# A change to a kernel

A Trainium2 kernel in Tile for eight cores. Each change is traced through the code before it is run; then its result is given, and at the end why.

## The inputs

From the reference program:

~~~python
D_MODEL = 1024
BATCH = 1
SEQ = 1024
DEPTH = 1
CHUNK = 64
Q_BLOCK = 128
HEAD_DIM = 64
FOX_HEADS = 8
SB_HEADS = 8
FOX_WIDTH = FOX_HEADS * HEAD_DIM
SB_WIDTH = SB_HEADS * HEAD_DIM
MIX_WIDTH = FOX_WIDTH + SB_WIDTH
IN_SPLITS = (FOX_WIDTH, FOX_WIDTH, FOX_WIDTH, FOX_WIDTH, FOX_HEADS,
             SB_WIDTH, SB_WIDTH, SB_WIDTH, SB_WIDTH)
IN_WIDTH = 4 * FOX_WIDTH + FOX_HEADS + 4 * SB_WIDTH
DEEPNORM_ALPHA = (2.0 * DEPTH) ** 0.25
DEEPNORM_BETA = (8.0 * DEPTH) ** -0.25
LN_EPS = 1e-5
kernel_name = "hybrid_fox_stickbreaking_deepnorm_adaln"
_drawn_inputs = setup_float32
def setup_float32(seed: int = 0) -> dict:
    key = jax.random.key(0)
    ks = jax.random.split(key, 16)
    x = jax.random.normal(ks[0], (BATCH, SEQ, D_MODEL), jnp.float32)
    c = jax.random.normal(ks[1], (BATCH, D_MODEL), jnp.float32)
    w_ada = jax.random.normal(ks[2], (DEPTH, D_MODEL, 3 * D_MODEL), jnp.float32) * (0.5 * D_MODEL ** -0.5)
    b_ada = 0.02 * jax.random.normal(ks[3], (DEPTH, 3 * D_MODEL), jnp.float32)
    col_scale = []
    for idx, w in enumerate(IN_SPLITS):
        is_value = idx in (2, 6)
        col_scale.append(jnp.full((w,), DEEPNORM_BETA if is_value else 1.0, jnp.float32))
    col_scale = jnp.concatenate(col_scale)
    w_in = jax.random.normal(ks[4], (DEPTH, D_MODEL, IN_WIDTH), jnp.float32) * (D_MODEL ** -0.5) * col_scale
    b_f = 2.0 + 0.5 * jax.random.normal(ks[5], (DEPTH, FOX_HEADS), jnp.float32)
    w_out = jax.random.normal(ks[6], (DEPTH, MIX_WIDTH, D_MODEL), jnp.float32) * (MIX_WIDTH ** -0.5) * DEEPNORM_BETA
    ln_g = 1.0 + 0.02 * jax.random.normal(ks[7], (DEPTH, D_MODEL), jnp.float32)
    ln_b = 0.02 * jax.random.normal(ks[8], (DEPTH, D_MODEL), jnp.float32)
    return {"x": x, "c": c, "w_ada": w_ada, "b_ada": b_ada, "w_in": w_in, "b_f": b_f,
            "w_out": w_out, "ln_g": ln_g, "ln_b": ln_b}
def setup_float32(seed=0):
    import zlib
    import numpy as np
    out = dict(_drawn_inputs(seed))
    spreads = {}
    factors = {'b_ada': 8.0, 'b_f': 64.0, 'ln_g': 8.19, 'ln_b': 8.56}
    for name, (base, spread) in spreads.items():
        noise = np.random.default_rng([zlib.crc32(name.encode()), seed]).standard_normal(out[name].shape)
        drawn = base * np.exp(spread * noise) if base else spread * noise
        out[name] = __import__('jax').numpy.asarray(drawn.astype(out[name].dtype))
    for name, factor in factors.items():
        out[name] = (out[name] * factor).astype(out[name].dtype)
    return out
def setup_inputs():
    return {k: jnp.asarray(v).astype(jnp.bfloat16) for k, v in setup_float32(0).items()}
~~~

## The kernel

This version passes the check below. Lines that stand in the diff are not repeated here, as marked.

~~~python
import contextlib
from concourse import mybir
import concourse.bass as bass
from concourse import dve_ops
from concourse.masks import make_identity
F32 = mybir.dt.float32
BF = mybir.dt.bfloat16
AF = mybir.ActivationFunctionType
ALU = mybir.AluOpType
ALPHA = 2.0 ** 0.25
EPS = 1e-5
NEG = -1e30
GROUPS = [list(range(8))]
PIECES = [(0, 512), (512, 768), (768, 1024)]
def input_shard_spec():
    cores = ("core_a", "core_b", "hbm")
    return {"c": (None, cores), "w_ada": (None, cores, None)}
def kernel(tc, ins, outs):
    nc = tc.nc
    ET = mybir.EngineType
# ... lines 21 to 27 stand in the diff
        _body(tc, nc, ins, outs[0], pid, sb, pa, pb, pc, es)
def _body(tc, nc, ins, out, pid, sb, pa, pb, pc, es):
    x, c, w_ada, b_ada = ins["x"], ins["c"], ins["w_ada"], ins["b_ada"]
    w_in, b_f, w_out = ins["w_in"], ins["b_f"], ins["w_out"]
    ln_g, ln_b = ins["ln_g"], ins["ln_b"]
    V, A, G, PE, SP = nc.vector, nc.scalar, nc.gpsimd, nc.tensor, nc.sync
# ... lines 34 to 40 stand in the diff
        return pc.tile([128, 512], dt, name=name, tag="C")
    def after(ins_, on):
        tc.add_manual_dep(ins_.ins, on.ins.name,
                          mybir.DependencyInfo(mybir.DependencyClass.Sync, mybir.DependencyReason.DATA), reason="queue order")
    def mm(out_, lhsT, rhs, start, stop=True, skip=False, **kw):
        return PE.matmul(out_, lhsT=lhsT, rhs=rhs, start=start, stop=stop, skip_group_check=skip, **kw)
    ccol = T([128, 1], BF, "ccol")
    A.dma_start(out=ccol[:], in_=c[0:1, :].rearrange("o p -> p o"))
    bada = T([24, 128], BF, "bada")
    A.dma_start(out=bada[:], in_=b_ada[0].rearrange("(t p) -> t p", p=128))
    xm = T([128, 1024], BF, "xm")
    for i in range(2):
        SP.dma_start(out=xm[:, i * 512:(i + 1) * 512], in_=x[0, bass.ds(pid * 128, 128), i * 512:(i + 1) * 512])
    wa = T([128, 3072], BF, "wa")
    SP.dma_start(out=wa[:, 0:2048], in_=w_ada[0, :, 0:2048])
    W = T([128, 8, 513], BF, "W")
    goff = {0: (0, 2056), 1: (512, 2568), 2: (1536, 3592), 3: (1024, 3080)}
    def loadw(g):
        return [SP.dma_start(
            out=W[:, :, g * 128 + s * 64: g * 128 + (s + 1) * 64],
            in_=w_in[0, :, bass.ds(pid * 64 + goff[g][s], 64)].rearrange("(t p) c -> p t c", p=128)) for s in range(2)]
# ... lines 62 to 98 stand in the diff
    tpc = PC("tpc", BF)
    PE.transpose(tpc[:, 0:24], bada[:], idb[0:24, 0:24])
# ... lines 101 to 144 stand in the diff
    SP.dma_start(out=bfc[:], in_=b_f[0:1, bass.ds(pid, 1)].to_broadcast([128, 1]))
    SP.dma_start(out=wa[:, 2048:3072], in_=w_ada[0, :, 2048:3072])
    loadw(2)
    wo = T([128, 8, 1024], BF, "wo")
# ... lines 149 to 245 stand in the diff
    for b in range(3):
# ... lines 247 to 304 stand in the diff
    def gmm(h, ts):
        if ts[0] == 0:
            gp[h] = PC(f"gp{h}")
# ... lines 308 to 327 stand in the diff
            if zdiag:
                mm(zp[:, 0:128], idh[a][64:128, :], mh2[a][64:128, :], False, skip=True)
        Lt = T([128, n2], BF, f"L_{h}_{j}")
        L[(h, j)] = Lt
        A.activation(Lt[:], zp[:, 0:n2], AF.Softplus)
        s0 = -3.0e38 if kc == 0 else mcol[:, i, 0:1]
        V.custom_op(dve_ops.TENSOR_TENSOR_REDUCE_ADD_MAX, out=junk[kc][:, 0:n1], in0=sp[:, 0:n1], in1=nfb[:, kc * 512:kc * 512 + n1],
# ... lines 335 to 467 stand in the diff
        V.bn_aggr(mv2[:], st2[:])
# ... lines 469 to 478 stand in the diff
        V.tensor_scalar(ve[:], va[:], -1.0, EPS / (ALPHA * ALPHA), op0=ALU.mult, op1=ALU.add)
        rs2 = T([128, 1], F32, f"rs2{i}")
        G.tensor_tensor(rs2[:], ve[:], mh[:], op=ALU.pow)
        t1 = T([128, cw], F32, f"t1{i}")
# ... lines 483 to 522 stand in the diff
~~~

## The check

Each version is built for the chip and then run in the instruction-level simulator with its race detector on. The run must end, and the outputs must be finite and agree with the reference within bounds. A version can fail by a data race, a semaphore race, a deadlock, NaN or inf, wrong values, a read of memory that it has not written, or a refusal by the build. The simulator fills memory that was never written with NaN and refuses most reads of bytes that still belong to an earlier tile. Tile gives a tile its slot at its first write; tiles of one tag take their slots in the order in which the code first writes them, while other ready work may be reordered; a deadlock over slots is found when the kernel is built.

## Change 1, to the kernel above

~~~diff
--- before.py
+++ after.py
@@ -21,7 +21,7 @@
     pid = nc.sync.partition_id()
     with contextlib.ExitStack() as es:
         sb = es.enter_context(tc.sbuf_pool(name="sb", bufs=1))
-        pa = es.enter_context(tc.psum_pool(name="pa", bufs=4))
+        pa = es.enter_context(tc.psum_pool(name="pa", bufs=2))
         pb = es.enter_context(tc.psum_pool(name="pb", bufs=3))
         pc = es.enter_context(tc.psum_pool(name="pc", bufs=1))
         es.enter_context(tc.manual_schedule(engines={ET.PE, ET.Activation, ET.DVE, ET.SP, ET.Pool}))
@@ -34,7 +34,7 @@
     def T(shape, dt, name):
         return sb.tile(shape, dt, name=name)
     def PA(name, dt=F32):
-        return pa.tile([128, 512], dt, name=name, tag="A")
+        return pa.tile([128, 2, 512], dt, name=name, tag="A")
     def PB(name, dt=F32):
         return pb.tile([128, 512], dt, name=name, tag="B")
     def PC(name, dt=F32):
@@ -62,37 +62,33 @@
     loadw(3)
     SP.dma_start(out=W[:, :, 512:513], in_=w_in[0, :, bass.ds(pid + 2048, 1)].rearrange("(t p) c -> p t c", p=128))
     loadw(0)
+    pieces = []
+    for i, (a0, a1) in enumerate(PIECES):
+        R = (a1 - a0) // 8
+        nt = 128 // R
+        pieces.append(dict(i=i, a0=a0, a1=a1, w=a1 - a0, h=a0 // 512, nj=a1 // 128, R=R, nt=nt, cw=1024 // nt,
+                           Y=T([128, a1 - a0], BF, f"Y{i}"), ya=T([128, 8, R], BF, f"ya{i}"),
+                           gat=T([128, 8, 1024 // nt], BF, f"gat{i}")))
+    allcol = T([128, 8, 16], F32, "allcol")
+    allgate = T([128, 8, 8], F32, "allgate")
+    uT = [T([128, 8, 4, 128], BF, f"uT{h}") for h in range(2)]
+    bufs = [allcol, uT[0], uT[1], allgate] + [p["ya"] for p in pieces] + [p["gat"] for p in pieces]
     idb = T([128, 128], BF, "idb")
     G.memset(idb[:], 0.0)
     G.affine_select(idb[:], idb[:], pattern=[[-1, 128]], compare_op=ALU.not_equal, fill=1.0, base=0, channel_multiplier=1)
     mh = T([128, 1], F32, "mh")
     G.memset(mh[:], -0.5)
-    allcol = T([128, 8, 16], F32, "allcol")
-    allgate = T([128, 8, 8], F32, "allgate")
-    uT = [T([128, 8, 4, 128], BF, f"uT{h}") for h in range(2)]
-    cc = es.enter_context(contextlib.ExitStack())
-    cx = cc.enter_context(tc.collective(replica_groups=GROUPS, shared_outs=[allcol[:], uT[0][:], uT[1][:], allgate[:]], sems=4))
-    qf = T([128, 1024], BF, "qf")
-    kf = T([128, 1024], BF, "kf")
-    qs = T([128, 1024], BF, "qs")
-    ks = T([128, 1024], BF, "ks")
-    vf = T([128, 8, 64], BF, "vf")
-    vs = T([128, 8, 64], BF, "vs")
-    ML = T([128, 8, 128], BF, "ML")
+    cx = es.enter_context(tc.collective(replica_groups=GROUPS, shared_outs=[b_[:] for b_ in bufs], sems=len(bufs)))
+    def exchange(k, src, **pat):
+        n_ = cx.remote_dma_broadcast_einops(bufs[k][:] if k not in (1, 2) else bufs[k][:].rearrange("p r t s -> p r (t s)"),
+                                            src, remote_sem=cx.sems[k], **pat)
+        return lambda: cx.wait_inc(cx.sems[k], n_, acquire=[bufs[k][:]])
     wrm = T([128, 512], BF, "wrm")
     V.memset(wrm[:], 0.0)
-    V.memset(ML[:], 0.0)
-    V.memset(qf[64:128, :], 0.0)
-    V.memset(kf[64:128, :], 0.0)
-    V.memset(kf[96:98, :], 1.0)
-    V.memset(qs[0:64, :], 0.0)
-    V.memset(ks[0:64, :], 0.0)
-    ones64 = T([128, 64], BF, "ones64")
-    V.memset(ones64[:], 1.0)
-    ones1 = T([1, 128], BF, "ones1")
-    V.memset(ones1[:], 1.0)
-    selS = T([128, 8, 32], BF, "selS")
-    V.memset(selS[:], 1.0)
+    def warm(n, name):
+        d_ = PC(name)
+        for _ in range(n):
+            mm(d_[:], wrm[:, 0:128], wrm[:], True)
     th = T([128, 1], F32, "th")
     cs = T([128, 1], BF, "cs")
     A.activation(th[:], ccol[:], AF.Tanh, scale=0.5)
@@ -101,44 +97,41 @@
     V.scalar_tensor_tensor(cs[:], th[:], 1.0, ccol[:], op0=ALU.add, op1=ALU.mult)
     bT = T([128, 24], F32, "bT")
     V.tensor_copy(bT[:], tpc[:, 0:24])
-    def warm(n):
-        dump = PC(f"dump{n}")
-        for _ in range(n):
-            mm(dump[:], wrm[:, 0:128], wrm[:], True)
-    warm(2)
-    def rstd_of(var_ap, eps, name):
-        ve = T([128, 1], F32, name + "e")
-        rs = T([128, 1], F32, name + "r")
-        V.tensor_scalar(ve[:], var_ap, eps, None, op0=ALU.add)
-        G.tensor_tensor(rs[:], ve[:], mh[:], op=ALU.pow)
-        return rs
+    ones64 = T([128, 64], BF, "ones64")
+    G.memset(ones64[:], 1.0)
+    ones1 = T([1, 128], BF, "ones1")
+    G.memset(ones1[:], 1.0)
+    selS = T([128, 8, 32], BF, "selS")
+    G.memset(selS[:], 1.0)
     G.affine_select(selS[:], selS[:], pattern=[[1, 8], [-1, 32]], compare_op=ALU.is_gt, fill=0.0, base=0, channel_multiplier=0)
     st = T([128, 2, 6], F32, "st")
     mv = T([128, 2], F32, "mv")
     for i in range(2):
         V.bn_stats(st[:, i, :], xm[:, i * 512:(i + 1) * 512])
     V.bn_aggr(mv[:], st[:].rearrange("p a b -> p (a b)"))
-    rs1 = rstd_of(mv[:, 1:2], EPS, "rs1")
+    ve1 = T([128, 1], F32, "ve1")
+    rs1 = T([128, 1], F32, "rs1")
+    V.tensor_scalar(ve1[:], mv[:, 1:2], EPS, None, op0=ALU.add)
+    G.tensor_tensor(rs1[:], ve1[:], mh[:], op=ALU.pow)
+    pm = PC("pm")
+    for j in range(16):
+        mm(pm[:, j:j + 1], wa[:, j * 128:(j + 1) * 128], cs[:], True)
     nmr = T([128, 1], F32, "nmr")
     xn = T([128, 1024], BF, "xn")
     xnT = [T([128, 512], BF, f"xnT{h}") for h in range(2)]
     V.scalar_tensor_tensor(nmr[:], mv[:, 0:1], -1.0, rs1[:], op0=ALU.mult, op1=ALU.mult)
     A.activation(xn[:, 512:1024], xm[:, 512:1024], AF.Identity, bias=nmr[:, 0:1], scale=rs1[:, 0:1])
     V.tensor_scalar(xn[:, 0:512], xm[:, 0:512], mv[:, 0:1], rs1[:, 0:1], op0=ALU.subtract, op1=ALU.mult)
-    pm = PC("pm")
+    col = T([128, 24], F32, "col")
+    V.tensor_scalar(col[:, 0:16], pm[:, 0:16], 0.5, None, op0=ALU.mult)
+    rcv_col = exchange(0, col[:, 0:16], repeat="R p f -> S p R f")
+    rcv_u = []
     for h in range(2):
         tp = PB(f"tp{h}", BF)
         for t in range(4):
             PE.transpose(tp[:, t * 128:(t + 1) * 128], xn[:, (h * 4 + t) * 128:(h * 4 + t + 1) * 128], idb[:])
-        if h == 0:
-            for j in range(16):
-                mm(pm[:, j:j + 1], wa[:, j * 128:(j + 1) * 128], cs[:], True)
         last_ev = V.tensor_copy(xnT[h][:], tp[:])
-    col = T([128, 24], F32, "col")
-    V.tensor_scalar(col[:, 0:16], pm[:, 0:16], 0.5, None, op0=ALU.mult)
-    inc1 = cx.remote_dma_broadcast_einops(uT[0][:].rearrange("p r t s -> p r (t s)"), xnT[0][:], remote_sem=cx.sems[1], repeat="R p f -> S p R f")
-    inc = cx.remote_dma_broadcast_einops(allcol[:], col[:, 0:16], remote_sem=cx.sems[0], repeat="R p f -> S p R f")
-    inc2 = cx.remote_dma_broadcast_einops(uT[1][:].rearrange("p r t s -> p r (t s)"), xnT[1][:], remote_sem=cx.sems[2], repeat="R p f -> S p R f")
+        rcv_u.append(exchange(1 + h, xnT[h][:], repeat="R p f -> S p R f"))
     for ins_ in loadw(1):
         after(ins_, last_ev)
     bfc = T([128, 1], BF, "bfc")
@@ -149,97 +142,106 @@
     wv = w_out[0].rearrange("(s r d) c -> s d r c", s=2, d=64)
     for s in range(2):
         SP.dma_start(out=wo[s * 64:(s + 1) * 64, :, :], in_=wv[s])
-    xr, lng, lnb = [], {}, {}
-    for i, (q0, q1) in enumerate(PIECES):
-        R = (q1 - q0) // 8
-        nt = 128 // R
-        cw = 1024 // nt
-        t_ = T([128, cw], BF, f"xr{i}")
+    lng, lnb = {}, {}
+    for p in pieces:
+        i, R, nt, cw = p["i"], p["R"], p["nt"], p["cw"]
+        p["xr"] = T([128, cw], BF, f"xr{i}")
         for e in range(nt):
-            SP.dma_start(out=t_[e * R:(e + 1) * R, :], in_=x[0, bass.ds(pid * R + q0, R), e * cw:(e + 1) * cw])
-        xr.append(t_)
+            SP.dma_start(out=p["xr"][e * R:(e + 1) * R, :], in_=x[0, bass.ds(pid * R + p["a0"], R), e * cw:(e + 1) * cw])
         if R not in lng:
             lng[R] = T([128, cw], BF, f"lng{R}")
             lnb[R] = T([128, cw], BF, f"lnb{R}")
             for e in range(nt):
                 SP.dma_start(out=lng[R][e * R:(e + 1) * R, :], in_=ln_g[0:1, e * cw:(e + 1) * cw].to_broadcast([R, cw]))
                 SP.dma_start(out=lnb[R][e * R:(e + 1) * R, :], in_=ln_b[0:1, e * cw:(e + 1) * cw].to_broadcast([R, cw]))
-    G.affine_select(ks[0:32, :].rearrange("p (b k) -> p b k", b=8), ks[0:32, :].rearrange("p (b k) -> p b k", b=8),
-                    pattern=[[-1, 8], [0, 128]], compare_op=ALU.not_equal, fill=-1.0, base=0, channel_multiplier=1)
-    ctri = T([128, 128], F32, "ctri")
-    G.memset(ctri[:], 1.0)
-    G.affine_select(ctri[:], ctri[:], pattern=[[1, 128]], compare_op=ALU.is_ge, fill=0.0, base=0, channel_multiplier=-1)
-    onesf = T([128, 128], F32, "onesf")
-    G.memset(onesf[:], 1.0)
-    idh = [T([128, 128], BF, f"idh{a}") for a in range(2)]
-    mh2 = [T([128, 128], BF, f"mh2{a}") for a in range(2)]
-    for a in range(2):
-        G.memset(idh[a][:], 0.0)
-        G.memset(mh2[a][:], 0.0)
-        for s in range(2):
-            r = slice(s * 64, s * 64 + 64)
-            G.affine_select(idh[a][r, :], idh[a][r, :], pattern=[[-1, 128]], compare_op=ALU.not_equal, fill=1.0, base=a * 64, channel_multiplier=1)
-        G.affine_select(mh2[a][0:64, :], mh2[a][0:64, :], pattern=[[-1, 128]], compare_op=ALU.is_ge, fill=NEG, base=a * 64, channel_multiplier=1)
-        G.affine_select(mh2[a][64:128, :], mh2[a][64:128, :], pattern=[[1, 128]], compare_op=ALU.is_gt, fill=NEG, base=-a * 64, channel_multiplier=-1)
-    idn = T([128, 128], BF, "idn")
-    G.memset(idn[:], 0.0)
-    G.affine_select(idn[:], idn[:], pattern=[[-1, 128]], compare_op=ALU.not_equal, fill=-1.0, base=0, channel_multiplier=1)
-    mF = T([128, 128], BF, "mF")
-    mS = T([128, 128], BF, "mS")
-    G.memset(mF[:], 0.0)
-    G.memset(mS[:], 0.0)
-    G.affine_select(mF[:], mF[:], pattern=[[1, 128]], compare_op=ALU.is_ge, fill=NEG, base=0, channel_multiplier=-1)
-    G.affine_select(mS[:], mS[:], pattern=[[1, 128]], compare_op=ALU.is_gt, fill=NEG, base=0, channel_multiplier=-1)
-    ntri = T([128, 128], BF, "ntri")
-    G.memset(ntri[:], -1.0)
-    G.affine_select(ntri[:], ntri[:], pattern=[[-1, 128]], compare_op=ALU.is_ge, fill=0.0, base=0, channel_multiplier=1)
-    pairM = {}
-    for R in lng:
-        nt = 128 // R
-        pairM[R] = T([128, 128], F32, f"pairM{R}")
-        G.memset(pairM[R][:], 0.0)
-        for k in range(-(nt - 1), nt):
-            G.affine_select(pairM[R][:], pairM[R][:], pattern=[[-1, 128]], compare_op=ALU.not_equal, fill=1.0 / nt, base=k * R, channel_multiplier=1)
-    cx.wait_inc(cx.sems[0], inc, acquire=[allcol[:]])
-    cx.wait_inc(cx.sems[1], inc1, acquire=[uT[0][:]])
-    cx.wait_inc(cx.sems[2], inc2, acquire=[uT[1][:]])
+    rcv_col()
+    for r_ in rcv_u:
+        r_()
     msum = T([128, 16], F32, "msum")
     V.tensor_reduce(msum[:], allcol[:].rearrange("p r j -> p j r"), axis=mybir.AxisListType.X, op=ALU.add)
+    sc1 = T([128, 8], F32, "sc1")
+    V.scalar_tensor_tensor(sc1[:], msum[:, 8:16], 1.0, bT[:, 8:16], op0=ALU.add, op1=ALU.add)
     shT = T([128, 8], BF, "shT")
     V.tensor_tensor(shT[:], msum[:, 0:8], bT[:, 0:8], op=ALU.add)
-    sc1 = T([128, 8], F32, "sc1")
-    V.scalar_tensor_tensor(sc1[:], msum[:, 8:16], 1.0, bT[:, 8:16], op0=ALU.add, op1=ALU.add)
     Wm = T([128, 8, 513], BF, "Wm")
-    def scalew(lo, hi):
+    def scalew(eng, lo, hi):
         for t in range(8):
-            V.tensor_scalar(Wm[:, t, lo:hi], W[:, t, lo:hi], sc1[:, t:t + 1], None, op0=ALU.mult)
+            eng.tensor_scalar(Wm[:, t, lo:hi], W[:, t, lo:hi], sc1[:, t:t + 1], None, op0=ALU.mult)
     bias = T([128, 3], F32, "bias")
     def biasof(gk):
         bp = PC(f"bp{gk}")
         for t in range(8):
             mm(bp[:, 0:1], W[:, t, gk * 128:(gk + 1) * 128], shT[:, t:t + 1], t == 0, t == 7)
         V.tensor_copy(bias[:, gk:gk + 1], bp[:, 0:1])
-    warm(8)
+    warm(2, "warm0")
     vbp = PC("vbp")
     for t in range(8):
         mm(vbp[0:1, 0:129], shT[:, t:t + 1], W[:, t, 384:513], t == 0, t == 7)
+    scalew(V, 384, 513)
+    scalew(G, 0, 128)
     vb = T([1, 3, 129], BF, "vb")
-    for i in range(3):
-        V.tensor_copy(vb[:, i, :], vbp[0:1, 0:129])
-    scalew(384, 513)
-    scalew(0, 128)
+    V.tensor_copy(vb[:], vbp[0:1, 0:129].rearrange("p (o c) -> p o c", o=1).to_broadcast([1, 3, 129]))
     biasof(0)
     qs8 = T([128, 1], F32, "qs8")
     V.tensor_scalar(qs8[:], bias[:, 0:1], 0.125, None, op0=ALU.mult)
+    warm(6, "warm1")
+    qa = T([128, 1024], BF, "qa")
+    ka = T([128, 1024], BF, "ka")
+    qf = T([128, 1024], BF, "qf")
+    kf = T([128, 1024], BF, "kf")
+    qs = T([128, 1024], BF, "qs")
+    ks = T([128, 1024], BF, "ks")
+    vf = T([128, 8, 64], BF, "vf")
+    vs = T([128, 8, 64], BF, "vs")
+    ML = T([128, 8, 128], BF, "ML")
+    NL = T([128, 8, 128], BF, "NL")
+    for t_ in (ks[0:64, :], ML[:], NL[:], qf[64:128, :], kf[64:128, :], qs[0:64, :]):
+        V.memset(t_, 0.0)
+    V.memset(kf[96:98, :], 1.0)
+    V.memset(qf[96:101, :], 1.0)
+    ctri = T([128, 128], F32, "ctri")
+    onesf = T([128, 128], F32, "onesf")
+    idf = T([128, 128], F32, "idf")
+    idn = T([128, 128], BF, "idn")
+    idh = [T([128, 128], BF, f"idh{a}") for a in range(2)]
+    mh2 = [T([128, 128], BF, f"mh2{a}") for a in range(2)]
+    mF = T([128, 128], BF, "mF")
+    mS = T([128, 128], BF, "mS")
+    ntri = T([128, 128], BF, "ntri")
+    pairM = {R: T([128, 128], F32, f"pairM{R}") for R in lng}
+    for t_, v_ in [(ctri, 1.0), (onesf, 1.0), (idf, 0.0), (idn, 0.0), (idh[0], 0.0), (idh[1], 0.0), (mh2[0], 0.0), (mh2[1], 0.0),
+                   (mF, 0.0), (mS, 0.0), (ntri, -1.0)] + [(m_, 0.0) for m_ in pairM.values()]:
+        V.memset(t_[:], v_)
+    ks8 = ks[0:32, :].rearrange("p (b k) -> p b k", b=8)
+    G.affine_select(ks8, ks8, pattern=[[-1, 8], [0, 128]], compare_op=ALU.not_equal, fill=-1.0, base=0, channel_multiplier=1)
+    G.affine_select(ctri[:], ctri[:], pattern=[[1, 128]], compare_op=ALU.is_ge, fill=0.0, base=0, channel_multiplier=-1)
+    G.affine_select(idn[:], idn[:], pattern=[[-1, 128]], compare_op=ALU.not_equal, fill=-1.0, base=0, channel_multiplier=1)
+    for a in range(2):
+        for s in range(2):
+            r = slice(s * 64, s * 64 + 64)
+            G.affine_select(idh[a][r, :], idh[a][r, :], pattern=[[-1, 128]], compare_op=ALU.not_equal, fill=1.0, base=a * 64, channel_multiplier=1)
+        G.affine_select(mh2[a][0:64, :], mh2[a][0:64, :], pattern=[[-1, 128]], compare_op=ALU.is_ge, fill=NEG, base=a * 64, channel_multiplier=1)
+        G.affine_select(mh2[a][64:128, :], mh2[a][64:128, :], pattern=[[1, 128]], compare_op=ALU.is_gt, fill=NEG, base=-a * 64, channel_multiplier=-1)
     vp = [PB(f"vp{b}") for b in range(3)]
-    for b in range(3):
-        n = 3 if b < 2 else 2
-        mm(vp[b][:, 0:n * 129], ones1[:], vb[:, 0:n, :].rearrange("p a b -> p (a b)"), True)
-    for half in range(2):
+    def vmm(half):
         for sti in range(8):
             b, i = divmod(sti, 3)
             for t in range(4 * half, 4 * half + 4):
                 mm(vp[b][:, i * 129:(i + 1) * 129], uT[half][:, sti, t % 4, :], Wm[:, t, 384:513], False, skip=True)
+    QK = [PA(f"qk{gk}") for gk in range(2)]
+    def qk(gk, ts):
+        for t in ts:
+            for h in range(2):
+                mm(QK[gk][:, h, :], Wm[:, t, gk * 128:(gk + 1) * 128], uT[t // 4][:, 4 * h:4 * h + 4, t % 4, :], t == 0, t == 7)
+    for b in range(3):
+        n = 3 if b < 2 else 2
+        mm(vp[b][:, 0:n * 129], ones1[:], vb[:, 0:n, :].rearrange("p a b -> p (a b)"), True)
+    vmm(0)
+    qk(0, range(0, 4))
+    vmm(1)
+    qk(0, range(4, 8))
+    scalew(G, 128, 256)
+    biasof(1)
     negb = T([128, 1], F32, "negb")
     V.tensor_scalar(negb[:], bfc[:], -1.0, None, op0=ALU.mult)
     nlf = T([128, 8], F32, "nlf")
@@ -247,58 +249,66 @@
         n = 3 if b < 2 else 2
         v3 = vp[b][:, 0:n * 129].rearrange("p (a b) -> p a b", b=129)
         A.activation(nlf[:, b * 3:b * 3 + n], v3[:, :, 128], AF.Softplus, bias=negb[:], scale=-1.0)
+    for b in range(3):
+        n = 3 if b < 2 else 2
+        v3 = vp[b][:, 0:n * 129].rearrange("p (a b) -> p a b", b=129)
         V.tensor_copy(vf[:, b * 3:b * 3 + n, :], v3[:, :, 0:64])
-        V.tensor_copy(vs[:, b * 3:b * 3 + n, :], v3[:, :, 64:128])
-    QK = [[PA(f"qk{gk}{h}") for h in range(2)] for gk in range(2)]
-    def qk(gk):
-        for t in range(8):
-            for h in range(2):
-                mm(QK[gk][h][:], Wm[:, t, gk * 128:(gk + 1) * 128], uT[t // 4][:, 4 * h:4 * h + 4, t % 4, :], t == 0, t == 7)
-    qk(0)
-    for h in range(2):
-        hs = slice(h * 512, (h + 1) * 512)
-        V.tensor_scalar(qf[0:64, hs], QK[0][h][0:64, :], bias[0:64, 0:1], 0.125, op0=ALU.add, op1=ALU.mult)
-        A.activation(qs[64:128, hs], QK[0][h][64:128, :], AF.Identity, bias=qs8[64:128, 0:1], scale=0.125)
-    scalew(128, 256)
-    biasof(1)
+        A.copy(vs[:, b * 3:b * 3 + n, :], v3[:, :, 64:128])
     nlx = T([128, 8], F32, "nlx")
     zer = T([128, 8], F32, "zer")
     V.memset(zer[:], 0.0)
     V.memset(nlx[:, 0:1], 0.0)
     V.tensor_tensor_scan(nlx[:, 1:8], nlf[:, 0:7], zer[:, 0:7], 0.0, op0=ALU.add, op1=ALU.add)
-    qk(1)
+    V.tensor_scalar(qa[:, 0:512], QK[0][:, 0, :], bias[:, 0:1], 0.125, op0=ALU.add, op1=ALU.mult)
+    A.activation(qa[:, 512:1024], QK[0][:, 1, :], AF.Identity, bias=qs8[:, 0:1], scale=0.125)
+    qk(1, range(0, 4))
     nfp = PC("nfp")
     mm(nfp[:, 0:8], ctri[:], nlf[:], True, False)
     mm(nfp[:, 0:8], onesf[:], nlx[:], False, True)
     nf = T([128, 8], F32, "nf")
+    r1 = T([128, 8], F32, "nr1")
+    r2 = T([128, 8], F32, "nr2")
+    nhl = T([128, 2, 8], BF, "nhl")
     V.tensor_copy(nf[:], nfp[:, 0:8])
-    nhi = T([128, 8], BF, "nhi")
-    nlo = T([128, 8], BF, "nlo")
-    V.tensor_copy(nhi[:], nf[:])
-    V.tensor_tensor(nlo[:], nf[:], nhi[:], op=ALU.subtract)
-    for h in range(2):
-        hs = slice(h * 512, (h + 1) * 512)
-        V.tensor_scalar(kf[0:64, hs], QK[1][h][0:64, :], bias[0:64, 1:2], None, op0=ALU.add)
-        A.activation(ks[64:128, hs], QK[1][h][64:128, :], AF.Identity, bias=bias[64:128, 1:2])
-    pg = PC("pg")
-    for j in range(8):
-        mm(pg[:, j:j + 1], wa[:, (16 + j) * 128:(17 + j) * 128], cs[:], True)
-    V.tensor_scalar(col[:, 16:24], pg[:, 0:8], 0.5, None, op0=ALU.mult)
-    inc3 = cx.remote_dma_broadcast_einops(allgate[:], col[:, 16:24], remote_sem=cx.sems[3], repeat="R p f -> S p R f")
-    cx.wait_inc(cx.sems[3], inc3, acquire=[allgate[:]])
-    cc.close()
+    V.tensor_copy(nhl[:, 0, :], nf[:])
+    V.tensor_tensor(r1[:], nf[:], nhl[:, 0, :], op=ALU.subtract)
+    V.tensor_copy(nhl[:, 1, :], r1[:])
+    V.tensor_tensor(r2[:], r1[:], nhl[:, 1, :], op=ALU.subtract)
+    G.tensor_copy(NL[:, :, 98], nhl[:, 0, :])
+    G.tensor_copy(NL[:, :, 99], nhl[:, 1, :])
+    G.tensor_copy(NL[:, :, 100], r2[:])
+    qk(1, range(4, 8))
     nfb = T([128, 1024], F32, "nfb")
     for h in range(2):
         nbp = PB(f"nbp{h}")
         for b in range(4):
             bl = h * 4 + b
-            mm(nbp[:, b * 128:(b + 1) * 128], nhi[:, bl:bl + 1].to_broadcast([128, 128]), idb[:], True, False)
-            mm(nbp[:, b * 128:(b + 1) * 128], nlo[:, bl:bl + 1].to_broadcast([128, 128]), idb[:], False, True)
+            for z in range(2):
+                mm(nbp[:, b * 128:(b + 1) * 128], nhl[:, z, bl:bl + 1].to_broadcast([128, 128]), idb[:], z == 0, z == 1)
         A.copy(nfb[:, h * 512:(h + 1) * 512], nbp[:])
-    scalew(256, 384)
+    V.tensor_scalar(ka[:, 0:512], QK[1][:, 0, :], bias[:, 1:2], None, op0=ALU.add)
+    A.activation(ka[:, 512:1024], QK[1][:, 1, :], AF.Identity, bias=bias[:, 1:2])
+    scalew(G, 256, 384)
     biasof(2)
     gb2 = T([128, 1], F32, "gb2")
     V.tensor_scalar(gb2[:], bias[:, 2:3], 0.5, None, op0=ALU.mult)
+    G.tensor_copy(qf[0:64, :], qa[0:64, :])
+    G.tensor_copy(qs[64:128, :], qa[64:128, :])
+    G.tensor_copy(kf[0:64, :], ka[0:64, :])
+    G.tensor_copy(ks[64:128, :], ka[64:128, :])
+    pg = PC("pg")
+    for j in range(8):
+        mm(pg[:, j:j + 1], wa[:, (16 + j) * 128:(17 + j) * 128], cs[:], True)
+    V.tensor_scalar(col[:, 16:24], pg[:, 0:8], 0.5, None, op0=ALU.mult)
+    exchange(3, col[:, 16:24], repeat="R p f -> S p R f")()
+    G.affine_select(mF[:], mF[:], pattern=[[1, 128]], compare_op=ALU.is_ge, fill=NEG, base=0, channel_multiplier=-1)
+    G.affine_select(mS[:], mS[:], pattern=[[1, 128]], compare_op=ALU.is_gt, fill=NEG, base=0, channel_multiplier=-1)
+    G.affine_select(ntri[:], ntri[:], pattern=[[-1, 128]], compare_op=ALU.is_ge, fill=0.0, base=0, channel_multiplier=1)
+    G.affine_select(idf[:], idf[:], pattern=[[-1, 128]], compare_op=ALU.not_equal, fill=1.0, base=0, channel_multiplier=1)
+    for R, m_ in pairM.items():
+        nt = 128 // R
+        for k in range(-(nt - 1), nt):
+            G.affine_select(m_[:], m_[:], pattern=[[-1, 128]], compare_op=ALU.not_equal, fill=1.0 / nt, base=k * R, channel_multiplier=1)
     gb = [T([128, 512], F32, f"gb{h}") for h in range(2)]
     gs = [T([128, 512], F32, f"gs{h}") for h in range(2)]
     gp = {}
@@ -308,20 +318,23 @@
         for t in ts:
             mm(gp[h][:], Wm[:, t, 256:384], uT[t // 4][:, 4 * h:4 * h + 4, t % 4, :], t == 0, t == 7)
         if ts[-1] == 7:
-            V.tensor_scalar(gb[h][:], gp[h][:], bias[:, 2:3], None, op0=ALU.add)
+            A.activation(gb[h][:], gp[h][:], AF.Identity, bias=bias[:, 2:3])
     L = {}
     mcol = T([128, 8, 2], F32, "mcol")
     junk = [T([128, 512], BF, f"junk{i}") for i in range(2)]
+    zhold = []
     def first(i, kc, h, j):
         n1 = min(512, (i + 1) * 128 - kc * 512)
         q0, q1 = max(j * 128, h * 512), (h + 1) * 512
         n2 = q1 - q0
         sp = PB(f"s1_{i}_{kc}")
-        zp = PA(f"z1_{h}_{j}")
+        if len(zhold) == 0:
+            zhold.extend([PA(f"z1_{h}_{j}")] * 2)
+        zp = zhold.pop()[:, len(zhold), :]
         sdiag = kc * 512 + n1 == (i + 1) * 128
         zdiag = q0 == j * 128
-        mm(sp[:, 0:n1], qf[0:64, i * 128:(i + 1) * 128], kf[0:64, kc * 512:kc * 512 + n1], True)
-        mm(zp[:, 0:n2], ks[64:128, j * 128:(j + 1) * 128], qs[64:128, q0:q1], True)
+        mm(sp[:, 0:n1], qa[0:64, i * 128:(i + 1) * 128], ka[0:64, kc * 512:kc * 512 + n1], True)
+        mm(zp[:, 0:n2], ka[64:128, j * 128:(j + 1) * 128], qa[64:128, q0:q1], True)
         for a in range(2):
             if sdiag:
                 mm(sp[:, n1 - 128:n1], idh[a][0:64, :], mh2[a][0:64, :], False, skip=True)
@@ -335,133 +348,126 @@
                     s0=s0, s1=1.0, accum_out=mcol[:, i, kc:kc + 1])
     def msplit(h):
         m = mcol[:, 4 * h:4 * h + 4, h]
-        r1 = T([128, 4], F32, f"r1_{h}")
+        r1_ = T([128, 4], F32, f"r1_{h}")
         mlv = ML[:, 4 * h:4 * h + 4, :]
         V.tensor_copy(mlv[:, :, 96], m)
-        V.tensor_tensor(r1[:], m, mlv[:, :, 96], op=ALU.subtract)
-        V.tensor_copy(mlv[:, :, 97], r1[:])
+        V.tensor_tensor(r1_[:], m, mlv[:, :, 96], op=ALU.subtract)
+        V.tensor_copy(mlv[:, :, 97], r1_[:])
     def mrow(h):
         mp = PC(f"mp{h}")
         for b in range(4):
             mm(mp[:, b * 128:(b + 1) * 128], ML[:, 4 * h + b, :], idn[:], True)
-        V.tensor_copy(qf[96:98, h * 512:(h + 1) * 512], mp[96:98, :])
+        A.copy(qf[96:98, h * 512:(h + 1) * 512], mp[96:98, :])
+    def nrow(h):
+        np_ = PC(f"nr{h}")
+        for b in range(4):
+            mm(np_[:, b * 128:(b + 1) * 128], NL[:, 4 * h + b, :], idb[:], True)
+        A.copy(kf[96:101, h * 512:(h + 1) * 512], np_[96:101, :])
+        G.memset(kf[96:98, h * 512:(h + 1) * 512], 1.0)
     def suffix(h):
         sp = PC(f"suf{h}")
         js = list(range(0 if h == 0 else 1, 4 * h + 4))
         started = set()
         for j in js:
             lo = max(j * 128 - h * 512, 0)
-            for qd in range(lo // 128, 4):
-                mm(sp[qd * 32:(qd + 1) * 32, 0:128], selS[:, j, :], L[(h, j)][:, qd * 128 - lo:qd * 128 - lo + 128],
-                   qd not in started, skip=True, tile_position=(0, qd * 32))
-                started.add(qd)
-        for qd in range(4):
-            V.tensor_copy(qs[0:8, h * 512 + qd * 128:h * 512 + (qd + 1) * 128], sp[qd * 32:qd * 32 + 8, 0:128])
+            for e in range(2):
+                l2 = max(lo, e * 256)
+                if l2 < (e + 1) * 256:
+                    mm(sp[e * 64:e * 64 + 32, l2 - e * 256:256], selS[:, j, :], L[(h, j)][:, l2 - lo:(e + 1) * 256 - lo],
+                       e not in started, skip=True, tile_position=(0, e * 64))
+                    started.add(e)
+        for e in range(2):
+            A.copy(qs[0:8, h * 512 + e * 256:h * 512 + (e + 1) * 256], sp[e * 64:e * 64 + 8, 0:256])
     p0 = [(0, 0, 0, 3), (1, 0, 0, 2), (2, 0, 0, 1), (3, 0, 0, 0)]
     p1 = [(4, 0, 1, 0), (4, 1, 1, 7), (5, 0, 1, 1), (5, 1, 1, 6), (6, 0, 1, 2), (6, 1, 1, 5), (7, 0, 1, 3), (7, 1, 1, 4)]
-    gmm(0, range(0, 4))
+    gmm(0, range(0, 8))
     for p in p0[:2]:
         first(*p)
-    gmm(0, range(4, 8))
+    nrow(0)
     for p in p0[2:]:
         first(*p)
     msplit(0)
     gmm(1, range(0, 4))
-    for p in p1[:3]:
+    for p in p1[:2]:
         first(*p)
     gmm(1, range(4, 8))
-    for p in p1[3:6]:
+    for p in p1[2:4]:
+        first(*p)
+    suffix(0)
+    for p in p1[4:6]:
         first(*p)
     mrow(0)
     for p in p1[6:]:
         first(*p)
+    nrow(1)
     msplit(1)
-    suffix(0)
     gsum = T([128, 8], F32, "gsum")
+    gT = T([128, 8], BF, "gT")
+    gall = T([128, 1024], BF, "gall")
+    wg = [T([128, 1024], BF, f"wg{r}") for r in range(8)]
     V.tensor_reduce(gsum[:], allgate[:].rearrange("p r j -> p j r"), axis=mybir.AxisListType.X, op=ALU.add)
     V.tensor_tensor(gsum[:], gsum[:], bT[:, 16:24], op=ALU.add)
-    gT = T([128, 8], BF, "gT")
     V.tensor_scalar(gT[:], gsum[:], 0.5 / ALPHA, None, op0=ALU.mult)
-    gall = T([128, 1024], BF, "gall")
-    wg = [T([128, 1024], BF, f"wg{r}") for r in range(8)]
     def gateall():
         for h in range(2):
             gtp = PB(f"gtp{h}")
             for r in range(4):
                 mm(gtp[:, r * 128:(r + 1) * 128], gT[:, 4 * h + r:4 * h + r + 1].to_broadcast([128, 128]), idb[:], True)
             V.tensor_copy(gall[:, h * 512:(h + 1) * 512], gtp[:])
-        for r in range(5):
+        for r in range(4):
             G.tensor_tensor(wg[r][:], wo[:, r, :], gall[:], op=ALU.mult)
-    pieces = []
-    for i, (a0, a1) in enumerate(PIECES):
-        pieces.append(dict(i=i, a0=a0, a1=a1, w=a1 - a0, h=a0 // 512, nj=a1 // 128, R=(a1 - a0) // 8,
-                           Y=T([128, a1 - a0], BF, f"Y{i}")))
-    def scores(pc_, j):
-        i, h = pc_["i"], pc_["h"]
-        q0, q1 = max(j * 128, pc_["a0"]), pc_["a1"]
+    def wgv():
+        for r in range(4, 8):
+            V.tensor_tensor(wg[r][:], wo[:, r, :], gall[:], op=ALU.mult)
+    def scores(p, j):
+        i, h = p["i"], p["h"]
+        q0, q1 = max(j * 128, p["a0"]), p["a1"]
         n = q1 - q0
         diag = q0 == j * 128
         if j == 0:
-            pc_["ofs"] = PB(f"ofs{i}")
-            pc_["rs"] = PB(f"rs{i}")
-        sp = PA(f"s2_{i}_{j}")
-        mm(sp[:, 0:n], kf[:, j * 128:(j + 1) * 128], qf[:, q0:q1], True)
+            p["ofs"] = PB(f"ofs{i}")
+            p["rs"] = PB(f"rs{i}")
+        sp = PA(f"se_{i}_{j}")
+        lo = q0 - max(j * 128, h * 512)
+        mm(sp[:, 0, 0:n], kf[:, j * 128:(j + 1) * 128], qf[:, q0:q1], True)
+        mm(sp[:, 1, 0:n], ks[:, j * 128:(j + 1) * 128], qs[:, q0:q1], True)
         if diag:
-            mm(sp[:, 0:128], idb[:], mF[:], False, skip=True)
-        P = T([128, n], BF, f"P_{i}_{j}")
-        A.activation(P[:], sp[:, 0:n], AF.Exp, bias=nf[:, j:j + 1])
-        ep = PA(f"e_{i}_{j}")
-        lo = q0 - max(j * 128, h * 512)
-        mm(ep[:, 0:n], ks[:, j * 128:(j + 1) * 128], qs[:, q0:q1], True)
-        mm(ep[:, 0:n], ntri[:], L[(h, j)][:, lo:lo + n], False, skip=True)
-        if diag:
-            mm(ep[:, 0:128], idb[:], mS[:], False, skip=True)
-        w = T([128, n], BF, f"w_{i}_{j}")
-        A.activation(w[:], ep[:, 0:n], AF.Exp)
-        pc_[j] = (P, w)
-    def pv(pc_, j):
-        P, w = pc_[j]
-        q0, q1 = max(j * 128, pc_["a0"]), pc_["a1"]
-        lo, wd = q0 - pc_["a0"], pc_["w"]
-        ofs, rs = pc_["ofs"], pc_["rs"]
-        mm(ofs[0:64, lo:wd], vf[:, j, :], P[:], j == 0, skip=True)
-        mm(ofs[64:128, lo:wd], vs[:, j, :], w[:], j == 0, skip=True)
-        hw = wd // 2
-        if lo < hw:
-            mm(rs[0:64, lo:hw], ones64[:], P[:, 0:hw - lo], j == 0, skip=True)
-        l2 = max(lo, hw)
-        mm(rs[64:128, l2 - hw:hw], ones64[:], P[:, l2 - lo:wd - lo], j == 0, skip=True)
-    def finish_attn(pc_):
-        i, wd, h = pc_["i"], pc_["w"], pc_["h"]
-        hw = wd // 2
-        go = pc_["a0"] - h * 512
+            mm(sp[:, 0, 0:128], idb[:], mF[:], False, skip=True)
+            mm(sp[:, 1, 0:128], idb[:], mS[:], False, skip=True)
+        mm(sp[:, 1, 0:n], ntri[:], L[(h, j)][:, lo:lo + n], False, skip=True)
+        Pw = T([128, 2, n], BF, f"Pw_{i}_{j}")
+        A.activation(Pw[:], sp[:, :, 0:n], AF.Exp)
+        p[j] = Pw
+    def pv(p, j):
+        Pw = p[j]
+        lo, wd = max(j * 128, p["a0"]) - p["a0"], p["w"]
+        ofs, rs = p["ofs"], p["rs"]
+        for b in range(lo // 128, wd // 128):
+            mm(rs[:, b:b + 1], Pw[:, 0, b * 128 - lo:(b + 1) * 128 - lo], ones64[:, 0:1], j == 0 and b == 0, skip=True)
+        mm(ofs[0:64, lo:wd], vf[:, j, :], Pw[:, 0, :], j == 0, skip=True)
+        mm(ofs[64:128, lo:wd], vs[:, j, :], Pw[:, 1, :], j == 0, skip=True)
+    def fin1(p):
+        i, nb = p["i"], p["w"] // 128
+        p["rc"] = T([128, nb], F32, f"rc{i}")
+        V.reciprocal(p["rc"][:], p["rs"][:, 0:nb])
+    def fin2(p):
+        i, wd, h = p["i"], p["w"], p["h"]
+        go = p["a0"] - h * 512
         gg = gs[h]
-        rc = T([64, wd], F32, f"rc{i}")
-        for s in range(2):
-            V.reciprocal(rc[:, s * hw:(s + 1) * hw], pc_["rs"][s * 64:(s + 1) * 64, 0:hw])
-        V.tensor_tensor(gg[0:64, go:go + wd], gg[0:64, go:go + wd], rc[:], op=ALU.mult)
-        V.tensor_tensor(pc_["Y"][:], pc_["ofs"][:, 0:wd], gg[:, go:go + wd], op=ALU.mult)
-        R = pc_["R"]
-        ya = T([128, 8, R], BF, f"ya{i}")
-        with tc.collective(replica_groups=GROUPS, shared_outs=[ya[:]], sems=1) as c_:
-            inc_ = c_.remote_dma_broadcast_einops(ya[:], pc_["Y"][:].rearrange("p (s f) -> p s f", s=8), remote_sem=c_.sems[0], rearrange="R P S F -> S P R F")
-            c_.wait_inc(c_.sems[0], inc_, acquire=[ya[:]])
-        pc_["ya"] = ya
-    def outproj(pc_):
-        i, R = pc_["i"], pc_["R"]
-        nt = 128 // R
-        cw = 1024 // nt
+        rb = p["rs"]
+        for b in range(wd // 128):
+            mm(rb[0:64, b * 128:(b + 1) * 128], p["rc"][:, b:b + 1].to_broadcast([128, 64]), idf[:], True)
+        V.tensor_tensor(gg[0:64, go:go + wd], rb[0:64, 0:wd], gg[0:64, go:go + wd], op=ALU.mult)
+        V.tensor_tensor(p["Y"][:], p["ofs"][:, 0:wd], gg[:, go:go + wd], op=ALU.mult)
+        exchange(4 + i, p["Y"][:].rearrange("p (s f) -> p s f", s=8), rearrange="R P S F -> S P R F")()
+    def outproj(p):
+        i, R, nt, cw = p["i"], p["R"], p["nt"], p["cw"]
         op = PC(f"op{i}")
-        pc_["op"] = op
-        mm(op[:, 0:cw], idb[:], xr[i][:], True, skip=True)
+        p["op"] = op
+        mm(op[:, 0:cw], idb[:], p["xr"][:], True, skip=True)
         for r in range(8):
             for e in range(nt):
-                mm(op[e * R:(e + 1) * R, 0:cw], pc_["ya"][:, r, :], wg[r][:, e * cw:(e + 1) * cw], False, skip=True, tile_position=(0, e * R))
-    def ln2(pc_):
-        i, R = pc_["i"], pc_["R"]
-        nt = 128 // R
-        cw = 1024 // nt
-        op = pc_["op"]
+                mm(op[e * R:(e + 1) * R, 0:cw], p["ya"][:, r, :], wg[r][:, e * cw:(e + 1) * cw], False, skip=True, tile_position=(0, e * R))
         st2 = T([128, 6], F32, f"st2{i}")
         mv2 = T([128, 2], F32, f"mv2{i}")
         V.bn_stats(st2[:], op[:, 0:cw])
@@ -469,10 +475,13 @@
         mq = T([128, 2], F32, f"mq{i}")
         V.tensor_copy(mq[:, 0:1], mv2[:, 0:1])
         V.scalar_tensor_tensor(mq[:, 1:2], mv2[:, 0:1], mv2[:, 0:1], mv2[:, 1:2], op0=ALU.mult, op1=ALU.add)
-        pp = PA(f"pp{i}")
-        mm(pp[:, 0:2], pairM[R][:], mq[:], True)
+        p["mq"] = mq
+    def ln2(p):
+        i, R, nt, cw, op = p["i"], p["R"], p["nt"], p["cw"], p["op"]
+        pp = op[:, cw:cw + 2] if cw < 512 else PA(f"pp{i}")[:, 0, 0:2]
+        mm(pp, pairM[R][:], p["mq"][:], True)
         m_ = T([128, 2], F32, f"mm{i}")
-        V.tensor_copy(m_[:], pp[:, 0:2])
+        V.tensor_copy(m_[:], pp)
         va = T([128, 1], F32, f"va{i}")
         V.scalar_tensor_tensor(va[:], m_[:, 0:1], m_[:, 0:1], m_[:, 1:2], op0=ALU.mult, op1=ALU.subtract)
         ve = T([128, 1], F32, f"ve{i}")
@@ -483,40 +492,40 @@
         V.scalar_tensor_tensor(t1[:], op[:, 0:cw], m_[:, 0:1], lng[R][:], op0=ALU.subtract, op1=ALU.mult)
         res = T([128, cw], BF, f"res{i}")
         V.scalar_tensor_tensor(res[:], t1[:], rs2[:, 0:1], lnb[R][:], op0=ALU.mult, op1=ALU.add)
-        gat = T([128, 8, cw], BF, f"gat{i}")
-        with tc.collective(replica_groups=GROUPS, shared_outs=[gat[:]], sems=1) as c_:
-            inc_ = c_.remote_dma_broadcast_einops(gat[:], res[:], remote_sem=c_.sems[0], repeat="R P F -> S P R F")
-            c_.wait_inc(c_.sems[0], inc_, acquire=[gat[:]])
-        ov = out[0, pc_["a0"]:pc_["a1"], :].rearrange("(r w) (e c) -> e w r c", r=8, e=nt)
+        exchange(4 + len(pieces) + i, res[:], repeat="R P F -> S P R F")()
+        ov = out[0, p["a0"]:p["a1"], :].rearrange("(r w) (e c) -> e w r c", r=8, e=nt)
         for e in range(nt):
-            (SP, A)[e % 2].dma_start(out=ov[e], in_=gat[e * R:(e + 1) * R, :, :])
+            SP.dma_start(out=ov[e], in_=p["gat"][e * R:(e + 1) * R, :, :])
     def tanhs():
         for h in range(2):
             tg = T([128, 512], F32, f"tg{h}")
             A.activation(tg[:], gb[h][:], AF.Tanh, scale=0.5)
             V.scalar_tensor_tensor(gs[h][:], tg[:], 1.0, gb[h][:], op0=ALU.add, op1=ALU.mult)
     units = [(p, j) for p in pieces for j in range(p["nj"])]
-    hooks = {1: lambda: (gateall(), mrow(1), suffix(1)), 2: tanhs}
     LAG = 2
-    tail = {}
-    for idx in range(len(units) + LAG):
+    todo = {}
+    def at(idx, f, *a_):
+        todo.setdefault(idx, []).append((f, a_))
+    at(1, gateall)
+    at(1, suffix, 1)
+    at(1, mrow, 1)
+    at(2, tanhs)
+    at(3, wgv)
+    idx = 0
+    while idx < len(units) + LAG or any(k >= idx for k in todo):
         if idx < len(units):
             scores(*units[idx])
-        if idx in hooks:
-            hooks[idx]()
-        if idx >= LAG:
+        if LAG <= idx < len(units) + LAG:
             p, j = units[idx - LAG]
             pv(p, j)
             if j == p["nj"] - 1:
-                finish_attn(p)
-                tail[idx + 3] = p
-        if idx == 3:
-            for r in range(5, 8):
-                V.tensor_tensor(wg[r][:], wo[:, r, :], gall[:], op=ALU.mult)
-        if idx in tail:
-            p = tail.pop(idx)
-            outproj(p)
-            ln2(p)
-    for idx in sorted(tail):
-        outproj(tail[idx])
-        ln2(tail[idx])
+                fin1(p)
+                last = p is pieces[-1]
+                at(idx + 1, fin2, p)
+                if last:
+                    at(idx + 2, warm, 8, "warm2")
+                at(idx + (3 if last else 7), outproj, p)
+                at(idx + (4 if last else 9), ln2, p)
+        for f, a_ in todo.pop(idx, []):
+            f(*a_)
+        idx += 1
~~~

### Trace

1. Hunks in order.
 - Pools: `pa` goes from 4 bufs to 2; the `PA` tile becomes `[128, 2, 512]`.
 - Set-up: `pieces` moves to the top with `Y`, `ya`, `gat`. One collective takes ten `bufs` and `sems=len(bufs)`. `exchange` is new.
 - Front end: `pm` moves before `xn`; `exchange` 0, 1, 2 replace the three broadcasts; constants move.
 - Projection: `scalew` takes an engine. `qa`, `ka` are whole tiles, later copied by Pool to `qf`, `kf`, `qs`, `ks`. `NL`, `nhl`, `nrow` carry `nf` as kf rows 98 to 100. `QK` is two two-bank tiles.
 - `first`: `zhold` shares one `PA` tile between two calls.
 - `suffix`: two 64-partition steps of 256 columns.
 - Attention: `scores` uses one two-bank tile and one Exp. `pv` puts row sums in columns of `rs`. `finish_attn` splits into `fin1` and `fin2`.
 - Tail: `ln2` may use `op[:, cw:cw+2]`. The loop uses `todo`, run after `pv`.

2. PSUM space. A `PA` tile is 2 × 512 × 4 = 4096 bytes, two banks. 2 × 2 + 3 + 1 = 8 banks, which is the whole PSUM. Each matmul addresses one half, so it stays in one bank. The Exp over `sp[:, :, 0:n]` reads two banks; the Trainium skill's advanced-details page says that one instruction may read several PSUM banks. Closed.

3. Collective numbering. `bufs` is allcol 0, uT 1 and 2, allgate 3, ya 4 to 6, gat 7 to 9. Calls use 0, `1 + h`, 3, `4 + i` and `4 + len(pieces) + i` = 7 + i. Each semaphore has one exchange and one wait with its own `n_`. Closed.

4. Front end. `pm` follows `tpc` in the one C slot. `bT` reads `tpc` before `pm` is read, with no later `tpc` writer. `wrm` is zeroed before `warm`. `vbp` is read by `vb` before `biasof(0)` needs C. The broadcast into `vb` reads 129 columns three times. Closed.

5. Does each half of `qf`, `kf`, `qs`, `ks` have a writer? Rows 0:64 of qf, kf and 64:128 of qs, ks come from Pool copies, SBUF to SBUF on the same partitions. The other halves are zeroed by V. `first` reads `qa`, `ka`, whose 0.125 scale is applied to both halves. Closed.

6. `nrow`: lhsT is `NL[:, 4*h+b, :]`, rhs `idb`, so output row m, column n is NL[n, block, m]. Rows 98, 99, 100 hold the three parts of `nf`; rows 96 and 97 hold zero and are then set to 1.0 by Pool. On the query side qf[98:101] is 1.0 and `mrow` fills 96 and 97 with the negated maximum. This stands in for the removed `bias=nf`. Closed.

7. `zhold`. First call: extend to two, pop, and `len(zhold)` is then 1, giving bank 1. Second call: pop, length 0, bank 0. Twelve calls make six complete pairs, each half a separate bank, so `start=True` in one does not clear the other. Closed.

8. `suffix(1)`: js is 1 to 7; j = 1 gives lo = 0, so both e = 0 and e = 1 start with columns 0:256 covered. j = 6 gives lo = 256: e = 0 has l2 = 256 and is skipped; e = 1 covers 0:256. j = 7 gives lo = 384: columns 128:256, slice 0:128 of L. Closed.

9. `rs` columns. At j = 0, b = 0 the start clears the bank's bits; b = 1 to 3 find clear bits and overwrite; later j adds. This is the first idiom of the Trainium skill's PSUM page, with disjoint columns. In `fin2`, `rb = p["rs"]` is overwritten after `reciprocal` has read it, a dependency that the tile tracks. Values close. The lifetime is longer, though: `rs` now needs PE again before it can be released.

10. C slots in the tail. The units number 4 + 6 + 8 = 18. Piece 0 ends with unit 3, so its `pv` is at idx 5: `fin2` at 6, `outproj` at 12, `ln2` at 14. Piece 1 ends with unit 9, `pv` at 11: 12, 18, 20. Piece 2 ends with unit 17, `pv` at 19: `fin2` 20, `warm2` 21, `outproj` 22, `ln2` 23. C tiles op0 (12 to 14), op1 (18 to 20), warm2 (21), op2 (22 to 23) do not overlap. The while condition keeps running while keys remain up to 23. Closed.

11. `ln2` with cw = 256 writes columns 256:258 of op's bank with `start=True`. The bits are cleared, the data in 0:256 stays, and no further accumulation follows. For piece 0, cw = 512, so `PA` is used. Closed.

12. B slots around a piece change: are three enough? `gtp0` and `gtp1` are read by V at idx 1 and need nothing more. At idx 2, `pv(p0, 0)` first writes rs0, then ofs0. At idx 5, `pv(p0, 3)` and `fin1` run; `fin1` only reads rs0, and `at(idx + 1, fin2, p)` puts `fin2` at 6.

13. idx 6 in code order:
 - `scores(*units[6])`, piece 1, j = 2, a PA tile.
 - `p, j = units[idx - LAG]` is units[4], piece 1, j = 0. `pv` first writes rs1, the third B slot, then `mm(ofs[0:64, lo:wd], ...)` first writes ofs1, the fourth B tile.
 - Only then `for f, a_ in todo.pop(idx, [])` runs `fin2(p0)`.

 rs0 is still to be written by `mm(rb[0:64, ...], ...)` and read by V; ofs0 is still to be read by the `Y` product, which needs the `gg` product, which needs that same `rb`. So neither rs0 nor ofs0 can be released before `fin2`'s PE matmuls, and rs1 itself lives to idx 12.

14. Can the `rb` matmuls pass the blocked ofs1 write? They are later in code on PE. The kernel opens `tc.manual_schedule(engines={ET.PE, ...})`, naming PE, so PE's stream is taken as the written order. The Trainium skill's TensorE page lets only LDWEIGHTS be pulled ahead; matmuls stay in program order. With that order ofs1 waits for rs0 or ofs0, and both wait for a matmul behind ofs1: a cycle. In the old code `finish_attn` ran inside idx 5 with no PE instruction between `rs` and its release, so no such wait existed. If the scheduler moved ready PE work over a blocked one, the cycle would dissolve; that is the remaining doubt.

15. The same pattern returns at idx 12: `pv` of units[10] (piece 2, j = 0) writes rs2 and ofs2 before `fin2(p1)`, with rs1 and ofs1 held. The idx 6 case is met first.

16. Remaining place: SBUF growth is `qa`, `ka`, `NL`, `idf`, about 6.5 KiB per partition, with smaller `rc`; growth is small.

17. Weighing. Arithmetic, bank layout and semaphore counts close. The one fault is four live B tiles on three slots at idx 6, with the release behind the blocked write on PE. It follows from the code order, not from timing. Forecast: a deadlock over the B slots, found when the kernel is built.

Verdict before the run: it deadlocks (chance of passing: 27 in 100).

### Result

The version deadlocked.

~~~text
concourse.bass_interp.DeadlockException: Deadlock detected!
Tile ofs1_924 (needed by I-955, InstMatmult from kernel.py::46) is waiting for a slot of tag 'B' of pool 'pb' (bufs=3); all of that tag's slots are held by ofs0_832, rs0_833, rs1_925.
If the tiles on a line above must be live at the same time, raise bufs= for their tag or give some of them another tag.
Core 0, ins I-956, InstMatmult from kernel.py::46 deadlocked waiting for instruction I-955, InstMatmult from kernel.py::46 to start in instruction I-956
Core 0, ins I-957, InstMatmult from kernel.py::46 deadlocked waiting for instruction I-956, InstMatmult from kernel.py::46 to start in instruction I-957
Core 0, ins I-961, InstTensorTensor from kernel.py::460 deadlocked waiting for instruction I-960, InstMatmult from kernel.py::46 to complete in instruction I-961
Core 0, ins I-961, InstTensorTensor from kernel.py::460 deadlocked waiting for instruction I-957, InstMatmult from kernels/tile_own_15efd
~~~

## Trying a fix

Steps 12 to 14 found it: ofs1_924 at I-955 needs a fourth B slot while ofs0_832, rs0_833 and rs1_925 hold all three, and I-961 waits for I-957 and I-960 behind it. A repair must put `fin2` before `pv`; moving the `todo` loop also mends step 15's idx 12.

~~~diff
--- before.py
+++ after.py
@@ -516,4 +516,6 @@
         if idx < len(units):
             scores(*units[idx])
+        for f, a_ in todo.pop(idx, []):
+            f(*a_)
         if LAG <= idx < len(units) + LAG:
             p, j = units[idx - LAG]
@@ -527,5 +529,3 @@
                 at(idx + (3 if last else 7), outproj, p)
                 at(idx + (4 if last else 9), ln2, p)
-        for f, a_ in todo.pop(idx, []):
-            f(*a_)
         idx += 1
~~~

At idx 6 and 12 `fin2` of the old piece now precedes the new `rs` and `ofs` writes, so two B tiles are held, the new `rs` takes the third slot and `ofs` reuses a freed one. Every `at` call inside the `pv` branch names a later idx, so no entry is lost. C tiles keep their order. The risk left is a fault past the deadlock, in values or a race that it hid; that weighs less than the closed cycle. Chance of passing: 80 in 100.

The patched version passed the check.

The run confirms the cause and that the moved `todo` loop cures the fault, step 15's idx 12 included; the patched version was not run on a chip. That a repair must put `fin2` before `pv` was too strong: the message also names more `bufs` or another tag, though all eight PSUM banks are already given out. The move is wider than `fin2` needs: `tanhs`, `wgv`, `outproj` and `ln2` also come before `pv` of their idx. Given up is the written order in which `pv` preceded `fin2` and, at idx 12 and 18, `outproj`, whose matmuls need exchanged data.

## Why change 1 failed

The rule is the message's: a tile waits until a slot of its tag is free. Here PE keeps the written order, so a release that needs a later PE matmul cannot come while an earlier one waits for the slot. Before the change, the old `finish_attn` protected these lines: it ran inside idx 5 with no PE work, so the slots could be freed without anything queued behind the next piece's first writes.

On a chip. The build stops while the instructions are being ordered, so no program exists and nothing reaches a chip.

The trace in hindsight. Steps 12 to 14 decided it, with step 13 naming the waiter and the three holders that the message prints. Step 5 is loose: both halves of `qa` take the 0.125 scale, and `ka` takes none. Recounted: 2 × 2 + 3 + 1 = 8 banks, 4 + 6 + 8 = 18 units, and 2048 × 3 + 512 = 6656 bytes, the 6.5 KiB of step 16. Step 14 left open whether `manual_schedule` keeps PE in written order; the chain of waits in the message settles that doubt. The second meeting, at idx 12 in step 15, was not reached in the failing version. In the patched version `fin2` of piece 1 comes before the first writes of piece 2 there, so two held tiles leave a slot for rs2, and ofs2 takes one that `fin2` frees.

To carry over. When a finishing step comes after the next unit's first writes, count the tiles of each tag live at that point against `bufs`, and check whether any release needs an instruction queued behind the waiting write on the same engine, here a matmul on PE.
